# A change to a kernel

A Trainium2 kernel in raw Bass. Each change is traced through the code before it is run; then its result is given, and at the end why.

## The inputs

From the reference program:

~~~python
D_MODEL = 1024
BATCH = 1
SEQ = 1024
DEPTH = 2
DEC_BATCH = 8
DEC_SEQ = 1
PAST_LEN = 1024
PAGE_SIZE = 128
MIX_W = D_MODEL
POOL_W = MIX_W // 2
POOL_WINDOWS = (2, 4, 8, 16)
POOL_GROUPS = len(POOL_WINDOWS)
POOL_GC = POOL_W // POOL_GROUPS
POOL_HIST = max(POOL_WINDOWS) - 1
ATTN_W = MIX_W - POOL_W
HEAD_DIM = 64
VDIM = 2 * HEAD_DIM
N_HEADS = ATTN_W // VDIM
IN_W = POOL_W + 3 * ATTN_W
D_FF = 2816
CONV_W = 3
ROPE_THETA = 10000.0
Q_BLOCK = 128
EPS = 1e-6
kernel_name = "hymba_pool_diffattn_convffn_step"
F32 = jnp.float32
_drawn_inputs = setup_inputs
def setup_inputs(seed: int = 0) -> dict:
    key = jax.random.key(seed)
    ks = jax.random.split(key, 24)
    n = lambda i, shape: jax.random.normal(ks[i], shape, F32)
    n_pages = PAST_LEN // PAGE_SIZE
    n_used = DEC_BATCH * n_pages
    n_pool = n_used + max(1, n_used // 4)
    page_table = jax.random.permutation(ks[0], n_pool)[:n_used].reshape(DEC_BATCH, n_pages).astype(jnp.int32)
    return {
        "x_prompt": n(1, (BATCH, SEQ, D_MODEL)),
        "x_sample": n(2, (DEC_BATCH, DEC_SEQ, D_MODEL)),
        "cache_k": n(3, (DEPTH, n_pool, PAGE_SIZE, N_HEADS, VDIM)),
        "cache_v": n(4, (DEPTH, n_pool, PAGE_SIZE, N_HEADS, VDIM)),
        "state_pool": n(5, (DEPTH, DEC_BATCH, POOL_HIST, POOL_W)),
        "state_conv": n(6, (DEPTH, DEC_BATCH, CONV_W - 1, D_FF)),
        "page_table": page_table,
        "norm1_g": 1.0 + 0.02 * n(7, (DEPTH, D_MODEL)),
        "w_in": n(8, (DEPTH, D_MODEL, IN_W)) * D_MODEL ** -0.5,
        "pool_w": n(9, (DEPTH, POOL_GROUPS, POOL_GC, POOL_GC)) * POOL_GC ** -0.5,
        "pool_scale": 1.0 + 0.1 * n(10, (DEPTH, POOL_W)),
        "lam_q1": 0.1 * n(11, (DEPTH, HEAD_DIM)),
        "lam_k1": 0.1 * n(12, (DEPTH, HEAD_DIM)),
        "lam_q2": 0.1 * n(13, (DEPTH, HEAD_DIM)),
        "lam_k2": 0.1 * n(14, (DEPTH, HEAD_DIM)),
        "subln_g": 1.0 + 0.02 * n(15, (DEPTH, VDIM)),
        "w_out": n(16, (DEPTH, MIX_W, D_MODEL)) * MIX_W ** -0.5,
        "norm2_g": 1.0 + 0.02 * n(17, (DEPTH, D_MODEL)),
        "w_up": n(18, (DEPTH, D_MODEL, 2 * D_FF)) * D_MODEL ** -0.5,
        "conv_w": n(19, (DEPTH, CONV_W, D_FF)) * CONV_W ** -0.5,
        "conv_b": 0.01 * n(20, (DEPTH, D_FF)),
        "w_down": n(21, (DEPTH, D_FF, D_MODEL)) * D_FF ** -0.5,
        "final_g": 1.0 + 0.02 * n(22, (D_MODEL,)),
    }
def setup_inputs(seed=0):
    import zlib
    import numpy as np
    out = dict(_drawn_inputs(seed))
    spreads = {}
    factors = {'subln_g': 4.849, 'conv_b': 21.941, 'final_g': 8.065, 'norm2_g': 2.806}
    for name, (base, spread) in spreads.items():
        noise = np.random.default_rng([zlib.crc32(name.encode()), seed]).standard_normal(out[name].shape)
        drawn = base * np.exp(spread * noise) if base else spread * noise
        out[name] = __import__('jax').numpy.asarray(drawn.astype(out[name].dtype))
    for name, factor in factors.items():
        out[name] = (out[name] * factor).astype(out[name].dtype)
    return out
~~~

## The kernel

This version passes the check below. Parts that the changes do not touch are left out, as marked.

~~~python
import math
from contextlib import ExitStack
import numpy as np
import concourse.bass as bass
from concourse import mybir
F32 = mybir.dt.float32
F32R = mybir.dt.float32r
I32 = mybir.dt.int32
BF16 = mybir.dt.bfloat16
ALU = mybir.AluOpType
ACT = mybir.ActivationFunctionType
AX_X = mybir.AxisListType.X
# ... lines 13 to 28 left out
TW = T // NT
KC = D_MODEL // P
FC = D_FF // P
QT_N = SEQ // P
FP = FC // 2
assert FC == 2 * FP
T_ORDER = (0, 2, 1)
X_FIRST, X_SECOND, X_THIRD = (0, 1, 2), (5, 6, 7, 8), (3, 4)
PAIRS = KC // 2
PARTS = [(a, min(P, TW - a)) for a in range(0, TW, P)]
CONV_TAPS = 3
SLOTS = 3
U_U = 2
def U_K(h):
    return 4 + 3 * h if h else 0
def U_Q(h):
    return 5 + 3 * h if h else 1
def U_V(h):
    return 6 + 3 * h
U_O, U_Z, U_FFN = 16, 24, 25
U_LAYER = U_FFN + 3 * FC
CHUNKS, RAW_CHUNKS, CHUNK_AT = 6, 3, 18
R_LAYER = U_LAYER + RAW_CHUNKS
ORDER = [7, 0, 6, 1, 5, 2, 4, 3]
FILL = [30, 36, 24, 34, 22, 32, 18, 20]
FILL_OUT = [27, 60, 63, 74, 66, 74, 66, 54]
FILL_TAIL = 20
CHUNK_ORDER = (0, 1, 2, 3, 4, 6, 5)
FIRST_OUT = [(0, 0), (0, 1), (0, 2), (1, 0), (1, 1), (1, 2), (0, 3), (0, 4), (1, 3), (0, 5), (0, 6), (1, 4), (1, 5),
# ... lines 58 to 63 stand in the diff
def rounds(i):
    return [list(range(a, min(a + 4, i + 1))) for a in range(0, i + 1, 4)]
def third(s, counts):
    return 0 if counts is FILL_OUT and s == 0 else counts[s] // 3
def slices_in(s, counts, size, part=None):
    a, b = sum(counts[:s]), sum(counts[:s + 1])
    if part == 0:
        b = a + 2 * third(s, counts)
    if part == 1:
        a += 2 * third(s, counts)
    if counts is FILL_OUT and size == SLICE_OUT:
        a, b = (n if n >= 2 * size else 0 for n in (a, b))
    return range(a // size, b // size)
CON = {}
for _name, _width in (("ident", P), ("ones", P), ("causal", P), ("rowsel", 8), ("partsel", 16), ("sign", 2),
                      ("compsel", 2), ("group", 1), ("neghalf", 1), ("eps", 1), ("eps_d", 1),
                      ("poolinv", 4), ("poolhead", 64), ("lam_init", DEPTH), ("idx_at", DEPTH * N_HEADS),
                      ("one_minus", DEPTH), ("cos", T), ("sin", T)):
    _at = sum(w for _, w in CON.values())
    CON[_name] = (_at, _width)
CON_W = sum(w for _, w in CON.values())
CON_SMALL = CON["cos"][0]
PAR = {}
for _name, _n in (("conv_w", CONV_TAPS * FC), ("conv_b", FC), ("norm1_g", KC), ("norm2_g", KC), ("pool_scale", 4),
                  ("subln_g", 1)):
    PAR[_name] = (sum(n for _, n in PAR.values()), _n)
PAR_W = sum(n for _, n in PAR.values())
LAMBDAS = ("lam_q1", "lam_k1", "lam_q2", "lam_k2")
def constants(n_pool):
# ... lines 93 to 123 left out
def hybrid_decoder_kernel(nc, x_prompt, x_sample, cache_k, cache_v, state_pool, state_conv, page_table, w_in, pool_w,
# ... lines 125 to 127 left out
    with ExitStack() as ctx:
# ... lines 129 to 149 left out
        stat = sb("stat", [P, 2, 8])
# ... lines 151 to 238 left out
        mix_hi_done, rms_sum = sem("mix_hi_done"), sem("rms_sum")
# ... lines 240 to 280 left out
        def claim(pe, name, b):
            USE[name] = (b, USES[b])
            if USES[b]:
                pe.wait_ge(bank_free[b], USES[b])
            USES[b] += 1
            return b
# ... lines 287 to 358 left out
        def _(pe):
# ... lines 360 to 363 left out
            def turn_x(t, b):
                claim(pe, ("x", t), b)
# ... lines 366 to 371 left out
            def turn_state(l):
                b = claim(pe, ("state", l), 7)
# ... lines 374 to 392 left out
            def sums(ni, i):
                b = claim(pe, ("sums", ni, i), 6)
# ... lines 395 to 399 left out
            def spread(ni, i):
                b = claim(pe, ("spread", ni, i), 7)
# ... lines 402 to 439 left out
            def in_slice(l, n, t, b):
                claim(pe, ("g", l, n, t), b)
# ... lines 442 to 449 left out
            def last_values(l, n, banks):
# ... lines 451 to 455 left out
                for t, k in first + both + [(NT - 1, k) for k in range(KC - lead, KC)]:
                    if k == 0:
                        to[t] = claim(pe, ("g", l, n, t), next(banks))
# ... lines 459 to 466 left out
            def first_out(l, banks):
                to = {}
                unit_ready(l, U_O)
                for t, n in FIRST_OUT:
                    c = CHUNK_ORDER[n]
                    if n == 0:
                        to[t] = claim(pe, ("g", l, U_O, t), next(banks))
# ... lines 474 to 481 left out
            def out_slice(l, m, t, b):
                claim(pe, ("g", l, U_O + m, t), b)
# ... lines 484 to 504 left out
            def y_part(l, h, banks):
                for t in range(NT):
                    b = claim(pe, ("y", l, h, t), next(banks))
# ... lines 508 to 513 left out
            def turn_k(it, r, b):
                claim(pe, ("kt", it, r), b)
# ... lines 516 to 522 left out
            def small_k(it, b=6):
                claim(pe, ("ks", it), b)
                pe.transpose(bank[0:8, b, 0:P], k_buf[it % 2][:, SEQ:T], ident).then_inc(bank_full[b], 1)
            def small_q(it):
                b = claim(pe, ("qs", it), 6)
                pe.wait_ge(roped, it * 2 + 2)
                pe.transpose(bank[0:8, b, 0:P], q_buf[it % 2][:, SEQ:T], ident).then_inc(bank_full[b], 1)
            def scores(it, s):
                i = ORDER[s]
                q, k = q_buf[it % 2], k_buf[it % 2]
                for c in range(2):
                    claim(pe, ("s", it, s, c), 2 + 2 * c)
# ... lines 535 to 548 left out
            def turn_p(it, s, r):
                b = claim(pe, ("p", it, s, r), 6)
# ... lines 551 to 554 left out
                ins.then_inc(bank_full[b], 1)
            def weigh(it, s):
                b = claim(pe, ("o", it, s), 7)
                i = ORDER[s]
                if s == 0:
                    freed(pe, ("vt", it, 1))
                for r, blocks in enumerate(rounds(i)):
                    freed(pe, ("p", it, s, r))
                    for n, j in enumerate(blocks):
                        ins = pe.matmul(bank[:, b, 0:P], a_T[:, r, n * P:(n + 1) * P], v_tok[:, j, :],
                                        start=(j == 0), stop=(j == i))
                ins.then_inc(bank_full[b], 1)
            def turn_out(it, n, b=6):
                claim(pe, ("to", it, n), b)
                if n == QT_N:
                    freed(pe, ("so", it))
                    pe.transpose(bank[:, b, 0:8], o_norm8, ident[0:8, 0:8]).then_inc(bank_full[b], 1)
                else:
                    freed(pe, ("o", it, n))
                    pe.transpose(bank[:, b, 0:P], o_norm, ident).then_inc(bank_full[b], 1)
            def turn_v(it, r, b):
                claim(pe, ("vt", it, r), b)
                l, h = it // N_HEADS, it % N_HEADS
                if r == 0:
                    freed(pe, ("g", l, U_V(h), NT - 1))
                for a in range(4):
                    i = 4 * r + a
                    ins = pe.transpose(bank[:, b, a * P:(a + 1) * P], v_T[:, i * P:(i + 1) * P], ident)
                ins.then_inc(bank_full[b], 1)
# ... lines 584 to 591 stand in the diff
                b = claim(pe, ("sl", it), 6)
                pe.wait_ge(qk_done, it + 1)
                pe.matmul(bank[:, b, 16:32], ones, comp8, start=True, stop=True)
                pe.wait_ge(soft_diag_done, it + 1)
                pe.matmul(bank[:, b, 0:16], ones[0:16, :], soft_diag, start=True, stop=True
                          ).then_inc(bank_full[b], 1)
            def spread_sums(it):
                b = claim(pe, ("sw", it), 7)
                pe.wait_ge(soft_sum_done, it + 1)
                pe.matmul(bank[:, b, 0:16], ones, soft_sum, start=True, stop=True).then_inc(bank_full[b], 1)
            def sample_values(it, half):
                b = claim(pe, ("sv", it, half), 6)
                if half == 0:
                    freed(pe, ("sw", it))
                for j in range(4):
                    page_landed(pe, it, DEC_BATCH + 4 * half + j)
                for t in range(RUN):
                    for j in range(4):
                        at = 4 * half + j
                        ins = pe.matmul(bank[32 * j:32 * j + 1, b, 0:P], wts[:, t, at:at + 1], page[:, j, t, :],
                                        start=(t == 0), stop=(t == RUN - 1))
                ins.then_inc(bank_full[b], 1)
            def sample_out(it, b):
                claim(pe, ("so", it), b)
                sel = c_("partsel")
                freed(pe, ("sv", it, 1))
                pe.matmul(bank[0:8, b, 0:P], sel[:, 0:8], parts_a, start=True, stop=False)
                pe.matmul(bank[0:8, b, 0:P], sel[:, 8:16], parts_b[:, :], start=False, stop=False)
                freed(pe, ("vs", it))
                pe.wait_ge(diag8_done, it + 1)
                pe.matmul(bank[0:8, b, 0:P], diag8, v_dup[:, :], start=False, stop=True).then_inc(bank_full[b], 1)
            def z_tile(l, i):
                for j in range(PAIRS):
                    b = claim(pe, ("z", l, i, j), (1, 4)[j % 2])
# ... lines 626 to 634 left out
            for l in range(DEPTH):
# ... lines 636 to 639 left out
                def u_out(j, i):
# ... lines 641 to 643 left out
                    b = claim(pe, ("g", l, j, T_ORDER[i]), next(banks))
# ... lines 645 to 657 left out
                b = claim(pe, ("rsv", l), 6)
# ... lines 659 to 670 left out
                small_q(it)
                small_k(it)
                for b in (3, 5):
                    idle(pe, b)
                scores(it, 0)
                take(values, SLICE)
                y_part(l, 3, iter((1, 6, 7)))
                take(values, SLICE)
                b = claim(pe, ("ut", l), 6)
                for h in range(N_HEADS):
                    ins = pe.transpose(bank[0:POOL_HIST, b, h * P:(h + 1) * P], utail[:, h, 0:POOL_HIST], ident)
                ins.then_inc(bank_full[b], 1)
                b = claim(pe, ("us", l), 0)
                for h in range(N_HEADS):
                    ins = pe.transpose(bank[0:8, b, h * P:(h + 1) * P], utail[:, h, POOL_HIST:POOL_HIST + 8], ident)
                ins.then_inc(bank_full[b], 1)
                banks = ring((0, 1))
                for h in range(N_HEADS):
                    it = l * N_HEADS + h
                    final = h == N_HEADS - 1
                    if final:
                        items = [("out", m, t) for m in range(KC) for t in range(NT)]
                        fill = slices(l, [("first", 0, 0)] + items[2:], banks)
                        counts = FILL_OUT
                    else:
                        items = [("in", u(h + 1), t) for u in (U_K, U_Q, U_V) for t in range(NT)]
                        if h == N_HEADS - 2:
                            items[7:] = [("values", U_V(h + 1), 0)]
                        fill = slices(l, items, banks)
# ... lines 700 to 706 stand in the diff
                            scores(it, s + 1)
                        elif not final:
                            scores(it + 1, 0)
                        if final and s == 0:
                            take(fill, 6)
                            turn_p(it, s, 0)
                            turn_v(it, 0, 5)
                            turn_v(it, 1, 3)
                            take(fill, 6)
                            turn_out(it - 1, QT_N - 1, 7)
                            turn_p(it, s, 1)
                            take(fill, 6)
                            small_v(it, 5)
                            turn_out(it - 1, QT_N, 3)
                            take(fill, 9)
                            weigh(it, s)
                            continue
                        turn_p(it, s, 0)
                        take(fill, part)
                        if s == 7 and not final:
                            small_q(it + 1)
                        if len(rounds(ORDER[s])) > 1:
                            turn_p(it, s, 1)
                        left = counts[s] - 2 * part
                        def some(n):
                            nonlocal left
                            n = 0 if final else n
                            take(fill, n)
                            left -= n
                        take(fill, part)
# ... lines 737 to 744 stand in the diff
                            some(2 if h else 0)
                            turn_v(it, 0, 5)
                            turn_v(it, 1, 3)
                            some(2)
                            small_v(it)
                            if h:
                                some(2)
                                turn_out(it - 1, QT_N, 5)
                        if s == 4:
                            if final:
# ... lines 755 to 761 stand in the diff
                                turn_k(it + 1, 0, 6)
                            take(fill, left - 4)
                            left = 4
                            if not final:
                                turn_k(it + 1, 1, 7)
                            sample_values(it, 0)
                        if s == 7:
                            if not final:
                                small_k(it + 1, 7)
                                some(left - 2)
                            else:
                                take(fill, 8)
# ... lines 774 to 779 stand in the diff
                            sample_out(it, next(banks))
                        weigh(it, s)
                it = l * N_HEADS + N_HEADS - 1
                take(fill, FILL_TAIL)
                turn_out(it, QT_N)
                z_tile(l, 0)
                turn_out(it, QT_N - 1)
                freed(pe, ("to", it, QT_N))
                z_tile(l, 1)
                freed(pe, ("to", it, QT_N - 1))
                z_tile(l, 2)
                ni = 2 * l + 1
                def wait_group(u, i=0):
                    if not (isinstance(u[1], int) and u[1] == 0):
                        pe.wait_ge(fg_free[u[0]], u[1])
                def up_out(j, i):
                    u = ffn_use(l, 0, j - 1)
                    if i == 0:
                        idle(pe, 2 * j)
                        wait_group(u)
                    if i == 1 and j == 0:
                        for b in (1, 4):
                            idle(pe, b)
                    return bank[:, 3 * u[0] + T_ORDER[i], 0:TW], (fg_full[u[0]] if i == NT - 1 else None)
                two_by_tile(ni, l, (U_FFN, U_FFN + 1), up_out)
                def up_unit(u, n, i=0, between=None):
                    unit_ready(l, n, i * 6)
                    wait_group(u)
                    for k in range(KC):
# ... lines 809 to 815 left out
                def turn_conv_state():
                    b = claim(pe, ("cst", l), 6)
# ... lines 818 to 823 left out
                def turn_kept():
                    b = claim(pe, ("kept", l), 7)
# ... lines 826 to 900 left out
                def tokens_into(i, n):
                    t = i * len(PARTS) + n
                    b = claim(pe, ("out", i, n), (4, 6, 4, 6, 4, 6, 4, 0, 6)[t])
# ... lines 904 to 1165 left out
        def _(pool):
# ... lines 1167 to 1182 left out
            def rms(it, n):
# ... lines 1184 to 1186 left out
                else:
                    pool.wait_ge(eps_done, it * QT_N + n + 1)
                    ss, eps = stat[:, n % 2, 6:7], stat[:, n % 2, 3:4]
# ... lines 1190 to 1216 left out
            for l in range(DEPTH):
# ... lines 1218 to 1233 left out
                for h in range(N_HEADS):
                    it = l * N_HEADS + h
                    final = h == N_HEADS - 1
                    for s in range(QT_N):
                        if s >= 1:
                            rms(it, s - 1)
                        elif h:
                            rms(it - 1, QT_N - 1)
                            rms(it - 1, QT_N)
                            if final:
                                for n in range(4):
                                    load(it, n)
                        if s == (1 if final else 0):
                            for n in range(4):
                                k_product(it, n)
                        if s == 1:
                            if final:
# ... lines 1251 to 1253 left out
                            if not final:
# ... lines 1255 to 1267 left out
                        if s == 5:
                            if not final:
# ... lines 1270 to 1275 left out
                        if s == 7 and not final:
# ... lines 1277 to 1280 left out
                        if final:
# ... lines 1282 to 1312 left out
        def _(act):
            class Steps:
# ... lines 1315 to 1320 left out
                def then(self, ins):
# ... lines 1322 to 1428 left out
            def exps(it, s):
# ... lines 1430 to 1434 left out
                st = stat[:, s % 2, :]
                act.wait_ge(att_bias, it * 2 * QT_N + 2 * s + 1)
                act.activation(probs[s % 2][:, 0:width], flat(b0)[:, 0:width], ACT.Exp, bias=st[:, 0:1], scale=-1.0,
                               accum_out=st[:, 4:5]).then_inc(bank_free[b0], 1)
                act.wait_ge(att_bias, it * 2 * QT_N + 2 * s + 2)
                act.activation(flat(b1)[:, 0:width], flat(b1)[:, 0:width], ACT.Exp, bias=st[:, 1:2], scale=-1.0,
                               accum_out=st[:, 5:6]).then_inc(exp1_done, 1)
            def square(it, n):
# ... lines 1443 to 1445 left out
                else:
                    b = full(act, ("o", it, n))
                    act.activation(junk, bank[:, b, 0:P], ACT.Square, accum_out=stat[:, n % 2, 6:7]
# ... lines 1449 to 1453 left out
            def take_out(it, n):
                l, h = it // N_HEADS, it % N_HEADS
                at, width = block_of(n)
                b = full(act, ("to", it, n))
                gain = p_at("subln_g", l, 0)
                if h == N_HEADS - 1:
                    act.activation(act_hi[:, KC - 1, at:at + width], bank[:, b, 0:width], ACT.Copy, scale=gain
                                   ).then_inc(mix_hi_done, 1)
                else:
                    act.activation(q_buf[it % 2][:, at:at + width], bank[:, b, 0:width], ACT.Copy, scale=gain
                                   ).then_inc(bank_free[b], 1)
# ... lines 1465 to 1491 left out
            for l in range(DEPTH):
# ... lines 1493 to 1543 left out
                take_v(it, 1)
                take_y(l, 3)
                take_v(it, 2)
                take_u_rows(l)
                for h in range(N_HEADS):
                    it = l * N_HEADS + h
                    final = h == N_HEADS - 1
                    for s in range(QT_N):
                        after = (it, s + 1) if s + 1 < QT_N else (it + 1, 0)
                        if s == 5:
                            soft_exps(it)
                        if s >= 1:
                            square(it, s - 1)
                        elif h:
                            square(it - 1, QT_N - 1)
                            square(it - 1, QT_N)
                        if h == N_HEADS - 2 and s == 7:
                            chunk_high(l, 0)
                            chunk_high(l, 1)
                        take_p(it, s, 0)
                        if s == 7 and not final:
                            take_small_q(it + 1)
                        if s + 1 < QT_N or not final:
                            exps(*after)
                        if len(rounds(ORDER[s])) > 1:
                            take_p(it, s, 1)
                        if not final:
                            for n in slices_in(s, FILL, SLICE, 0):
                                if h < N_HEADS - 2 or n < 7:
# ... lines 1573 to 1580 stand in the diff
                            take_v(it + 1, NT - 2)
                        if final and s == 0:
                            chunk_high(l, 4)
                        if s == 0:
                            take_small_v(it)
                            if h:
                                take_out(it - 1, QT_N)
                            if final:
                                chunk_high(l, 6)
                                chunk_high(l, 5)
                            split_hi(l, U_V(h + 1))
                        if s == 5:
                            if not final:
                                take_k_tok(it + 1)
                            take_values(it, 0)
                        if s == 7:
                            if not final:
                                take_small_k(it + 1)
                            if h == N_HEADS - 2:
                                chunk_high(l, 2)
                            take_values(it, 1)
                        if final:
                            for n in slices_in(s, FILL_OUT, NT * SLICE_OUT):
                                split_hi(l, U_O + SLOTS + n)
                        else:
                            for n in slices_in(s, FILL, SLICE, 1):
                                if h < N_HEADS - 2 or n < 7:
# ... lines 1608 to 1613 stand in the diff
                square(it, QT_N)
                square(it, QT_N - 1)
                for n in range(sum(FILL_OUT) // (NT * SLICE_OUT), KC):
                    split_hi(l, U_O + SLOTS + n)
                take_out(it, QT_N)
                def added_z(i, j):
                    if i == 0 and j == PAIRS - 1:
                        take_out(it, QT_N - 1)
                    freed(act, ("z", l, i, j))
                norm_steps = norm(2 * l + 1, lambda k: p_at("norm2_g", l, k), added_z, lambda: None, lambda: None)
                next(norm_steps)
                split_hi(l, U_FFN + 2)
                next(norm_steps)
                act.activation(small[:, 44:45], ones[:, 0:1], ACT.Silu)
                b = full(act, ("cst", l))
                act.activation(conv_st, bank[:, b, 0:16 * FC], ACT.Copy).then_inc(bank_free[b], 1)
                next(norm_steps, None)
                def split_ffn(j, i, last_use):
                    r = raw_of(l, U_FFN + j)
                    landed(act, r, 2 * i)
                    f_full(act, last_use)
                    act.activation(w_hi[:, slot_of(l, U_FFN + j), :], w_raw[:, r % SLOTS, 0:1024], ACT.Copy
                                   ).then_inc(w_hi_done, 1)
                def conv(c, u):
                    if isinstance(c, int) and c == 0:
                        act.wait_ge(ext0_done, 2 * (l + 1))
                    else:
                        f_freed(act, u)
                    act.activation(conv_c, ext[:, 2:1050], ACT.Identity, bias=p_at("conv_b", l, c),
# ... lines 1643 to 1729 left out
        def _(dve):
            class Steps:
# ... lines 1732 to 1737 left out
                def then(self, ins):
# ... lines 1739 to 1755 left out
            def page_rows():
# ... lines 1757 to 1759 left out
                step.then(dve.tensor_copy(page_f, pages[:, :]))
                step.then(dve.tensor_scalar(page_f, page_f, float(GROUPS), c_("group"), ALU.mult, ALU.add))
                step.then(dve.tensor_tensor(idx_f, page_f[:, None, :].broadcast_to([P, DEPTH * N_HEADS, DEC_BATCH]),
# ... lines 1763 to 1770 left out
            def lambda_sums():
                dve.wait_ge(lam_in_s, 16)
                for n in range(2):
                    step.then(dve.tensor_tensor(lam_in[:, 2 * n, :], lam_in[:, 2 * n, :], lam_in[:, 2 * n + 1, :],
                                                ALU.mult))
                step.then(dve.tensor_reduce(lam[:, 0:2], lam_in[:, 0, :].rearrange("p (l d) -> p l d", l=DEPTH),
# ... lines 1777 to 1790 left out
            def lambdas_ready():
                dve.wait_ge(lam_exp, 1)
                step.then(dve.tensor_tensor(lam[:, 0:2], lam[:, 4:6], lam[:, 6:8], ALU.subtract))
                step.then(dve.tensor_tensor(lam[:, 0:2], lam[:, 0:2], c_("lam_init"), ALU.add))
# ... lines 1795 to 1801 left out
            def norm(ni, gains, add_pair, between=None):
# ... lines 1803 to 1809 left out
                def branch(i, n):
# ... lines 1811 to 1815 left out
                    ins = dve.tensor_tensor(sq[:, 0:width], sq[:, 0:width], sq[:, width:2 * width], ALU.add)
# ... lines 1817 to 1874 left out
            def rope_q_sum(it):
# ... lines 1876 to 1878 left out
                step.then(dve.tensor_tensor(qk8, q[:, SEQ:T], k_buf[it % 2][:, SEQ:T], ALU.mult))
# ... lines 1880 to 1882 left out
            def pooled(l):
# ... lines 1884 to 1908 left out
                def pool(h):
# ... lines 1910 to 1916 left out
                    for k in range(h + 1):
                        back, lo = 1 << k, (2 << k) - 1
                        dst = (pool_a, pool_b)[k % 2]
                        step.then(dve.tensor_tensor(dst[:, lo:1167], src[:, lo - back:1167 - back], src[:, lo:1167],
# ... lines 1921 to 1924 left out
                        dve.wait_ge(k_out_s, 16 * (l * N_HEADS + 1))
                    step(dve.scalar_tensor_tensor(out=d[:, 0:SEQ], in0=src[:, 15:15 + SEQ], scalar=c_at("poolinv", h),
                                                  in1=ue[:, 15:15 + SEQ], op0=ALU.mult, op1=ALU.subtract))
                    step.then(dve.scalar_tensor_tensor(out=d[:, SEQ:T], in0=src[:, 1039 + 15:1167:16],
                                                       scalar=c_at("poolinv", h), in1=ue[:, 1039 + 15:1167:16],
                                                       op0=ALU.mult, op1=ALU.subtract))
                    step.then(dve.tensor_tensor(d[:, 0:16], src[:, 15:31], c_at("poolhead", h * 16, 16), ALU.mult))
                    dve.tensor_tensor(d[:, 0:16], d[:, 0:16], ue[:, 15:31], ALU.subtract).then_inc(d_done, 1)
                everything = (0, 1, 2)
                take_u(0, everything)
                pool(0)
                take_u(1, everything)
                pool(1)
                take_u(2, everything)
                pool(2)
                take_u(3, everything)
                pool(3)
            def scale_rope(l):
                for i in range(NT):
                    freed(dve, ("spread", 2 * l, i))
                dve.wait_ge(rope_in, 16 * (l + 1))
                step(dve.tensor_tensor(cos, cos, rb, ALU.mult))
                step(dve.tensor_tensor(sin, sin, rb, ALU.mult))
                step(dve.tensor_copy(rb16[:, 0:8], rb[:, SEQ:T]))
                step(dve.tensor_copy(rb16[:, 8:16], rb[:, SEQ:T]))
                dve.wait_ge(dve_step, step.n)
            def maxima(it, s):
                width = (ORDER[s] + 1) * P
                for c in range(2):
                    b = full(dve, ("s", it, s, c))
                    dve.tensor_reduce(stat[:, s % 2, c:c + 1], flat(b)[:, 0:width], AX_X, ALU.min
                                      ).then_inc(att_bias, 1)
            def combine(it, s):
                width = (ORDER[s] + 1) * P
                st = stat[:, s % 2, :]
                freed(dve, ("s", it, s, 0))
                dve.wait_ge(exp1_done, it * QT_N + s + 1)
                step.then(dve.reciprocal(st[:, 7:8], st[:, 5:6]))
                step.then(dve.tensor_scalar(st[:, 7:8], st[:, 7:8], st[:, 4:5], neg_lam[it // N_HEADS], ALU.mult,
                                            ALU.mult))
                b = USE["s", it, s, 1][0]
                pr = probs[s % 2][:, 0:width]
                dve.scalar_tensor_tensor(out=pr, in0=flat(b)[:, 0:width], scalar=st[:, 7:8], in1=pr, op0=ALU.mult,
                                         op1=ALU.add).then_inc(bank_free[b], 1)
                dve.tensor_scalar(st[:, 3:4], st[:, 4:5], VDIM * EPS, st[:, 4:5], ALU.mult, ALU.mult
                                  ).then_inc(eps_done, 1)
            def normalise(it, n):
                dve.wait_ge(att_rms, it * (QT_N + 1) + turn_of(it, n) + 1)
                if n == QT_N:
                    b = USE["so", it][0]
                    dve.tensor_scalar(o_norm8, bank[0:8, b, 0:P], ss8, None, ALU.mult).then_inc(bank_free[b], 1)
                else:
                    b = USE["o", it, n][0]
                    dve.tensor_scalar(o_norm, bank[:, b, 0:P], stat[:, n % 2, 6:7], None, ALU.mult
                                      ).then_inc(bank_free[b], 1)
            def mix_low(l, n):
                at, width = block_of(n)
                dve.wait_ge(mix_hi_done, l * (QT_N + 1) + turn_of(N_HEADS - 1, n) + 1)
                b = USE["to", l * N_HEADS + N_HEADS - 1, n][0]
                dve.scalar_tensor_tensor(out=act_lo[:, KC - 1, at:at + width], in0=bank[:, b, 0:width],
                                         scalar=p_at("subln_g", l, 0),
                                         in1=act_hi[:, KC - 1, at:at + width].bitcast(F32),
                                         op0=ALU.mult, op1=ALU.subtract).then_inc(bank_free[b], 1)
            def k_sum(it, b):
                dve.wait_ge(k_mul, it * DEC_BATCH + b + 1)
                src = page[:, b % 4, :, :].rearrange("p j (c d) -> p j c d", c=2)
                dve.tensor_reduce(s_score[:, :, b, :].rearrange("p c j -> p j c"), src, AX_X, ALU.add
                                  ).then_inc(k_red, 1)
            def take_v(it, r):
                if r == 0:
                    if it:
                        dve.wait_ge(v_out_s, 16 * it)
                    if it % N_HEADS == 0:
                        dve.wait_ge(y_spilled[0], 16 * (it // N_HEADS + 1))
                b = full(dve, ("vt", it, r))
                dve.tensor_tensor(v_tok[:, 4 * r:4 * r + 4, :], bank[:, b, :].rearrange("p (a b) -> p a b", a=4),
# ... lines 2001 to 2006 left out
            def soft_least(it):
                b = full(dve, ("sm", it))
                dve.tensor_reduce(soft_row, bank[0:16, b, 0:P], AX_X, ALU.min).then_inc(bank_free[b], 1)
                freed(dve, ("sm", it))
                dve.tensor_scalar(soft_diag, ident[0:16, 0:16], soft_row, None, ALU.mult).then_inc(soft_diag_done, 1)
            def soft_shift(it):
                b = full(dve, ("sl", it))
                past, least = bank[:, b, 0:16], bank[:, b, 32:48]
                step.then(dve.tensor_copy(soft_own, bank[:, b, 16:32]))
                step.then(dve.tensor_tensor(least, past, soft_own, ALU.min))
                step.then(dve.tensor_tensor(soft.rearrange("p c b j -> p (c b) j")[:, :, 0:RUN],
                                       s_score.rearrange("p c b j -> p (c b) j"),
                                       least.rearrange("p (n a) -> p n a", a=1).broadcast_to([P, 16, RUN]),
                                       ALU.subtract))
                dve.tensor_tensor(soft.rearrange("p c b j -> p (c b) j")[:, :, RUN], soft_own, least,
                                  ALU.subtract).then_inc(bank_free[b], 1)
# ... lines 2023 to 2026 left out
            def soft_weights(it):
# ... lines 2028 to 2031 left out
                step.then(dve.tensor_tensor(total, total, soft.rearrange("p c b j -> p (c b) j")[:, :, RUN], ALU.add))
                step.then(dve.reciprocal(bank[:, b, 16:32], total))
                step.then(dve.tensor_scalar(bank[:, b, 24:32], bank[:, b, 24:32], neg_lam[l], None, ALU.mult))
                step(dve.tensor_tensor(second.rearrange("p j b -> p b j"), soft[:, 1, :, :],
                                       ratio[:, 1].broadcast_to([P, 8, RUN + 1]), ALU.mult))
                step.then(dve.tensor_tensor(wts.rearrange("p j b -> p b j"), soft[:, 0, :, :],
# ... lines 2038 to 2042 left out
                m, t = divmod(n, NT)
                b = full(dve, ("g", l, U_O + m, t))
                rows = resid[:, m, cols(t)]
                dve.tensor_tensor(rows, bank[:, b, 0:TW], rows, ALU.add).then_inc(bank_free[b], 1)
            def chunk_low(l, c):
                dve.wait_ge(chunk_hi, l * (CHUNKS + 1) + CHUNK_ORDER.index(c) + 1)
                dve.tensor_tensor(act_lo[:, c, :], chunk_buf(l, c), act_hi[:, c, :].bitcast(F32), ALU.subtract
                                  ).then_inc(chunk_lo, 1)
            for l in range(DEPTH):
                def add_down(i, j):
                    if l:
                        u = end_use(l - 1, i, j)
                        f_full(dve, u)
                        rows = resid[:, 2 * j:2 * j + 2, tile_of(i)]
                        dve.tensor_tensor(rows, pair(l - 1, u[0]), rows, ALU.add).then_inc(fg_free[u[0]], 1)
                for _ in norm(2 * l, lambda k: p_at("norm1_g", l, k), add_down, None if l else between_first):
                    if l == 0:
                        lambdas_ready()
                it = l * N_HEADS
                scale_rope(l)
                rope_k(it)
                rope_q_parts(it)
                rope_q_sum(it)
                pooled(l)
                maxima(it, 0)
                combine(it, 0)
                for h in range(N_HEADS):
                    it = l * N_HEADS + h
                    final = h == N_HEADS - 1
# ... lines 2072 to 2077 stand in the diff
                            maxima(*after)
                        if final and s == 0:
                            chunk_low(l, 2)
# ... lines 2081 to 2087 stand in the diff
                        if h == N_HEADS - 2 and s == 7:
                            chunk_low(l, 1)
                        if final and s == 0:
                            take_v(it, 0)
                            take_v(it, 1)
                        if final and s == 1:
                            add_out(l, 0)
# ... lines 2095 to 2100 stand in the diff
                        if final and s >= 1:
                            for n in slices_in(s, FILL_OUT, SLICE_OUT, 0):
                                if n >= 2:
                                    add_out(l, n)
                        if s == 5:
                            soft_weights(it)
                        if final and s >= 1:
                            mix_low(l, s - 1)
                        if final and s == 0:
                            for c in (3, 4, 6, 5):
                                chunk_low(l, c)
                        for b in ((), (0, 1, 2, 3), (4, 5), (6, 7))[s] if final and s < 4 else KEYS_IN[s]:
                            k_sum(it, b)
                        if s == 3:
# ... lines 2115 to 2123 stand in the diff
                        elif s == 5:
                            rope_q_parts(it + 1)
                            rope_q_sum(it + 1)
                it = l * N_HEADS + N_HEADS - 1
                normalise(it, QT_N)
                normalise(it, QT_N - 1)
                for n in range(sum(FILL_OUT) // SLICE_OUT, KC * NT):
                    add_out(l, n)
                mix_low(l, QT_N)
                def add_z(i, j):
                    if i == 1 and j == 0:
                        mix_low(l, QT_N - 1)
                    b = full(dve, ("z", l, i, j))
                    rows = resid[:, 2 * j:2 * j + 2, tile_of(i)]
                    dve.tensor_tensor(rows, bank[:, b:b + 2, 0:TW], rows, ALU.add).then_inc(bank_free[b], 1)
                u0 = ffn_use(l, 0, -1)
                samples = ext[:, 1026:1050].rearrange("p (b j) -> p b j", b=8)
                for _ in norm(2 * l + 1, lambda k: p_at("norm2_g", l, k), add_z):
                    step(dve.memset(ext[:, 0:2], 0.0))
                    f_full(dve, u0)
                    g = grp(u0[0])
                    step(dve.tensor_copy(ext[:, 2:2 + 2 * TW].rearrange("p (a b) -> p a b", a=2), g[:, 0:2, :]))
                    step(dve.tensor_copy(ext[:, 2 + 2 * TW:2 + SEQ], g[:, 2, 0:TW - 8]))
                    dve.tensor_copy(samples[:, :, 2], g[:, 2, TW - 8:TW]).then_inc(fg_free[u0[0]], 1)
                def take_a(c, u):
                    rows = ext[:, 1026:1050].rearrange("p (b j) -> p b j", b=8)
                    dve.wait_ge(rows_kept, l * FC + c)
                    dve.tensor_copy(rows[:, :, 0:2], conv_st[:, sl(16 * c, 16)].rearrange("p (b j) -> p b j", b=8)
                                    ).then_inc(ext_done, 1)
# ... lines 2153 to 2289 left out
~~~

## The check

Each version is built for the chip and then run in the instruction-level simulator with its race detector on. The run must end, and the outputs must be finite and agree with the reference within bounds. A version can fail by a data race, a semaphore race, a deadlock, NaN or inf, wrong values, a read of memory that it has not written, or a refusal by the build. The simulator fills memory that was never written with NaN and refuses most reads of bytes that still belong to an earlier tile.

## Change 1, to the kernel above

~~~diff
--- before.py
+++ after.py
@@ -58,6 +58,7 @@
              (1, 6)]
 KEYS_IN = [(0, 1), (2, 3), (4, 5), (6, 7), (), (), (), ()]
 AHEAD = [4, 0, 0, 0, 0, 0, 6, 0]
+LATE = (1, 2, 3, 4)
 SLICE, SLICE_OUT = 3 * KC, 3 * (KC - 1)
 assert sum(FILL) == 9 * SLICE and sum(FILL_OUT) + FILL_TAIL == KC * NT * SLICE_OUT
 RING_U = (2, 5, 0, 3, 1, 4)
@@ -584,8 +585,8 @@
             def small_v(it, b=6):
                 claim(pe, ("vs", it), b)
                 pe.transpose(bank[0:8, b, 0:P], v_T[:, SEQ:T], ident).then_inc(bank_full[b], 1)
-            def turn_minima(it):
-                b = claim(pe, ("sm", it), 6)
+            def turn_minima(it, b):
+                claim(pe, ("sm", it), b)
                 pe.wait_ge(soft_min_done, it + 1)
                 pe.transpose(bank[0:16, b, 0:P], soft_min, ident).then_inc(bank_full[b], 1)
             def spread_minima(it):
@@ -700,7 +701,7 @@
                         counts = FILL
                     for s in range(QT_N):
                         part = third(s, counts)
-                        if s == 1:
+                        if s == 1 or (s == 5 and not final):
                             for b in (3, 5):
                                 idle(pe, b)
                         if s + 1 < QT_N:
@@ -737,8 +738,12 @@
                         some(AHEAD[s])
                         if s == 5:
                             spread_sums(it)
+                        late = not final and s in LATE
+                        if s == 7:
+                            some(3)
                         if s >= 1:
-                            turn_out(it, s - 1)
+                            if not late:
+                                turn_out(it, s - 1)
                         elif h:
                             turn_out(it - 1, QT_N - 1)
                         if s == 0:
@@ -755,7 +760,7 @@
                                 take(fill, 6)
                                 left -= 6
                             some(3)
-                            turn_minima(it)
+                            turn_minima(it, 6 if final else 5)
                         if s == 5:
                             if not final:
                                 some(3)
@@ -774,6 +779,8 @@
                                 left -= 8
                             sample_values(it, 1)
                         take(fill, left)
+                        if late:
+                            turn_out(it, s - 1, 3 if s == 4 else 6)
                         if s == 4:
                             spread_minima(it)
                         if s == 7:
@@ -1573,8 +1580,10 @@
                                     (take_k, take_q, take_v)[n // NT](it + 1, n % NT)
                         if final and s == 0:
                             chunk_high(l, 3)
+                        late = not final and s in LATE
                         if s >= 1:
-                            take_out(it, s - 1)
+                            if not late:
+                                take_out(it, s - 1)
                         elif h:
                             take_out(it - 1, QT_N - 1)
                         if h == N_HEADS - 2 and s == 7:
@@ -1608,6 +1617,8 @@
                                     (take_k, take_q, take_v)[n // NT](it + 1, n % NT)
                             if h == N_HEADS - 2 and s == 7:
                                 take_v(it + 1, NT - 1)
+                            if late:
+                                take_out(it, s - 1)
                             if s in (3, 6):
                                 split_hi(l, (U_K, U_Q)[s // 6](h + 2))
                 it = l * N_HEADS + N_HEADS - 1
@@ -2072,6 +2083,9 @@
                     for s in range(QT_N):
                         after = (it, s + 1) if s + 1 < QT_N else (it + 1, 0)
                         follows = s + 1 < QT_N or not final
+                        ahead, behind = s == QT_N - 1 and not final, s == 1 and not final
+                        if ahead:
+                            normalise(it, s - 1)
                         if h == N_HEADS - 2 and s == 7:
                             chunk_low(l, 0)
                         if follows:
@@ -2081,7 +2095,8 @@
                         if s == 5:
                             soft_sums(it)
                         if s >= 1:
-                            normalise(it, s - 1)
+                            if not ahead and not behind:
+                                normalise(it, s - 1)
                         elif h:
                             normalise(it - 1, QT_N - 1)
                             normalise(it - 1, QT_N)
@@ -2095,6 +2110,8 @@
                             add_out(l, 1)
                         if follows:
                             combine(*after)
+                        if behind:
+                            normalise(it, s - 1)
                         if s == 0 and not final:
                             take_v(it, 0)
                             take_v(it, 1)
@@ -2115,9 +2132,9 @@
                             soft_minima(it)
                         if s == 4:
                             soft_least(it)
+                            soft_shift(it)
                             if not final:
                                 rope_k(it + 1)
-                            soft_shift(it)
                         if final:
                             for n in slices_in(s, FILL_OUT, SLICE_OUT, 1):
                                 add_out(l, n)
~~~

### Trace

1. The diff, in order.
 - `LATE = (1, 2, 3, 4)` is a new constant.
 - `turn_minima` takes its bank from the caller.
 - PE also idles banks 3 and 5 at s=5 when not final.
 - PE skips `turn_out(it, s - 1)` at s=1..4 (not final) and adds `some(3)` at s=7.
 - `turn_minima` uses bank 5 when not final, otherwise 6.
 - PE issues the late `turn_out` after `take(fill, left)`, in bank 3 at s=4 and bank 6 otherwise.
 - ACT moves `take_out(it, s - 1)` after the second set of slices for the same s.
 - DVE moves `normalise(it, 6)` ahead of the maxima at s=7.
 - DVE moves `normalise(it, 0)` behind `combine(it, 2)` at s=1. This touches `stat` and bank 7.
 - DVE runs `soft_shift` before `rope_k`.

2. Bank footprint. `ORDER = [7, 0, 6, 1, 5, 2, 4, 3]` gives score widths of 1024, 128, 896, 256, 768, 384, 640 and 512 columns. Even tiles fill banks 2-3 and 4-5; odd tiles fill only 2 and 4. Is bank 5 still holding scores at s=4? PE first issues `scores(it, 5)`, whose `claim(pe, ("s", it, s, c), 2 + 2 * c)` waits until banks 2 and 4 were released for tile 4. Those releases cover the two-bank views: the c=0 exp of tile 4 reads banks 2-3, and `combine(it, 4)` reads banks 4-5. Tile 5 is 384 columns wide and leaves 3 and 5 alone. `turn_minima(it, 5)` and the late `turn_out(it, 3, 3)` therefore land in drained banks.

3. Reuse afterwards. `scores(it, 6)` at s=5 writes banks 3 and 5 without claiming them. The new `s == 5 and not final` arm idles both first: bank 5 is released by `soft_least` and bank 3 by `take_out(it, 3)`. In the final head neither bank is borrowed at s=4, because `late` is false and the minima go to 6. This closes.

4. Names and counts. `full` and `freed` work from the name that PE claimed, so moving a bank moves the consumer's wait. `soft_least` uses `b = full(dve, ("sm", it))`, and `take_out` uses `full(act, ("to", it, n))`. The late `turn_out` calls `claim(pe, ("to", it, n), b)`, so the new bank is recorded for both.

5. Can the late order on PE and ACT deadlock? At s=1, PE runs scores 2, P turns, all the fill, `turn_out(it, 0)`, then `weigh(it, 1)`. ACT runs square 0, `take_p`, `exps(it, 2)`, slices, then `take_out(it, 0)`. Cumulative FILL is 30, 66, 90, 124, 146, against a slice of 24, so ACT takes slices 1, 2, 3-4 and 5 at s=1..4, each finished by PE before its late turn. Bank 6 is next claimed at s=2 by `turn_p`, after ACT's `take_out`. At s=4, `spread_minima` waits for bank 6's previous user and `soft_diag_done`; `soft_least` precedes `soft_shift` on DVE, and `normalise(it, 3)` is earlier still. On the printed lines no cycle appears.

6. `ahead` at s=7: `normalise(it, 6)` waits for `att_rms`, which follows `square(it, 6)` on `weigh(it, 6)`, issued at the end of PE's s=6. It needs nothing from `maxima(it + 1, 0)`. It reads slot 0, column 6, while those maxima write slot 0, columns 0 and 1. It closes.

7. `behind` at s=1: which `stat` columns are shared? Slot `n % 2` is 0 for n=0 and for tile 2. `normalise(it, 0)` reads `stat[:, n % 2, 6:7]`, column 6. `combine(it, 2)` writes columns 7 and 3 of slot 0: `dve.tensor_scalar(st[:, 3:4], st[:, 4:5], VDIM * EPS, ...)`. DVE's own read of column 6 is disjoint from these. Column 6 is next written by `square(it, 2)`, after `weigh(it, 2)`, whose bank 7 claim lies behind `normalise(it, 0)`.

8. Who else reads column 3? Pool does, in `rms(it, n)`: `pool.wait_ge(eps_done, it * QT_N + n + 1)` followed by `ss, eps = stat[:, n % 2, 6:7], stat[:, n % 2, 3:4]`. The eps for tile 0 is slot 0, column 3, the very bytes that `combine(it, 2)` overwrites. The `eps_done` wait orders the read after `combine(it, 0)`; it sets no upper limit.

9. What held the overwrite back before? At s=1 DVE ran `normalise(it, 0)`, whose `dve.wait_ge(att_rms, ...)` waits for Pool's result for tile 0, and only then `combine(it, 2)`. That wait placed Pool's read of column 3 before DVE's rewrite. The moved call puts the wait after the rewrite. At other s the pair stays: at s=2 `normalise(it, 1)` still precedes `combine(it, 3)`.

10. Does another chain close it? `combine(it, 2)` waits for `("s", it, 2, 0)` to be freed and for `exp1_done >= it * 8 + 3`, both from ACT's `exps(it, 2)`. ACT reaches that after `square(it, 0)` and `take_p(it, 1, 0)`; the square feeds `rms(it, 0)` but does not wait for it. `exps(it, 2)` waits on `att_bias` from `maxima(it, 2)`, which waits on PE's scores. `turn_p(it, 1, 0)` rests on `combine(it, 1)`. PE's first need of `normalise(it, 0)` in s=1 is the late `turn_out` and then `weigh(it, 1)`, both after `scores(it, 2)` and the P turns. DVE's `k_sum` calls at s=0 wait for key products 0 and 1; Pool issues those in s=0, ahead of `rms(it, 0)` in s=1. No printed line leads from Pool's read to DVE's write. A few leading lines of `exps` and `square` are left out; nothing printed makes either wait for Pool's rms.

11. Numbers for it=0. Pool may run `rms(0, 0)` once `eps_done >= 1` and square 0 is finished. DVE needs only tile 2's exps, then writes column 3 and takes `eps_done` to 3. If Pool is late it reads tile 2's epsilon. The Trainium skill's overview says engines are independent and synchronise only through semaphores; here none stands between the read and the write. The same gap occurs for every non-final head.

12. Weighing. Banks 3 and 5 and the late turns are covered by claims and idles, and no cycle was found. The fault is the WAR on `stat[:, 0, 3:4]`, between Pool's `rms(it, 0)` and DVE's `combine(it, 2)`. In time Pool probably reads first, so values might survive, but the pair is unordered and first met in head 0 at s=1. The forecast is that the race detector reports a data race there.

Verdict before the run: it fails with a data race (chance of passing: 8 in 100).

### Result

The version failed with a data race.

~~~text
RaceCondition: Single-core race (core 0)
WRITE(stat_58) without proper synchronization with prior op READ(stat_58) which is Pool instruction #28, but this WRITE is only synchronized with Pool instructions through #25.
Prior Instruction I-10783 :  PL TensorTensor wait:S[att_eps]>=1 out=[dt.float32@stat_58_set+6:[[16, 128], [1, 1]]] in=[dt.float32@stat_58_set+6:[[16, 128], [1, 1]], dt.float32@stat_58_set+3:[[16, 128], [1, 1]]] op=AluOpType.add  update:S[rms_sum]++1
Current Instruction I-14424 : DVE TensorScalarPtr out=[dt.float32@stat_58_set+3:[[16, 128], [1, 1]]] in=[dt.float32@stat_58_set+4:[[16, 128], [1, 1]], 0.000128, dt.float32@stat_58_set+4:[[16, 128], [1, 1]]] op0=AluOpType.mult reverse0=False op1=AluOpType.mult reverse1=False apply_transpose=False is_tensor_scalar_addr=False is_scalar_tensor_tensor=False is_tensor_tensor_scan=False negate_second_output=False  update:S[att_eps]++1
~~~

## Trying a fix

Steps 8 and 9 found it: Pool's add on `stat_58_set+3`, instruction #28, waits `att_eps>=1`, so it is `rms(0, 0)`; DVE's write of that column in `combine(0, 2)` is synchronized only through #25. The write needs the `att_rms` wait that `behind` moved past it.

~~~diff
--- before.py
+++ after.py
@@ -1978,4 +1978,6 @@
                 dve.scalar_tensor_tensor(out=pr, in0=flat(b)[:, 0:width], scalar=st[:, 7:8], in1=pr, op0=ALU.mult,
                                          op1=ALU.add).then_inc(bank_free[b], 1)
+                if s == 2:
+                    dve.wait_ge(att_rms, it * (QT_N + 1) + turn_of(it, 0) + 1)
                 dve.tensor_scalar(st[:, 3:4], st[:, 4:5], VDIM * EPS, st[:, 4:5], ALU.mult, ALU.mult
                                   ).then_inc(eps_done, 1)
~~~

The added wait uses the count of `normalise(it, 0)`, so Pool's read of column 3 precedes its rewrite, while `normalise(it, 0)` stays behind `combine`. Other tiles keep an earlier `normalise` before their write. Deadlock is unlikely: `square(it, 0)` and Pool's rms need nothing from this write, and the kernel before waited even earlier. The main remaining risk is a hidden second fault in the moved banks or the `soft_shift` order, whose helpers are partly left out. Chance of passing: 85 in 100.

The patched version passed the check.

The run confirms the added `att_rms` wait in the simulator; the patched version was not run on a chip. It cures the fault: tile 0's statistic is complete before the epsilon column is rewritten. In the final head `normalise(it, 0)` has already waited for the same count, so the wait there is redundant. `normalise(it, 0)` stays behind `combine(it, 2)`; only the epsilon write gives up its early start.

## Why change 1 failed

A wait for at least a count fixes the earliest read, not the latest: `eps_done` lets Pool read column 3, and something else must hold back its next writer. Before the change, the `att_rms` wait inside `normalise(it, 0)` did that. The rule comes from the code and the message; the Trainium skill's big-picture page adds that engines order themselves only through semaphores. On a chip a late Pool would take tile 2's epsilon; this was not run.

The trace in hindsight. The trace's forecast was right, and for the reported cause. Steps 8 to 10 decided it: Pool's read of column 3, the lost wait, and the search for another chain. Recounted, `eps_done` reaches 3 with `combine(0, 2)`, and the slice ranges of step 5 hold. Step 9's link from `att_rms` back to Pool's read, and step 10's leading lines of `exps` and `square`, rested on left-out lines; the message and the passing run bear them out. The patched version keeps the late turns, the borrowed banks 3 and 5, the `ahead` and `behind` calls and the `soft_shift` order, which settles steps 2 to 6 for the simulator only.

To carry over. When a call that contains a wait moves behind another call on the same engine, list the bytes that the overtaking calls read and write, and find what still orders them against other engines' writes of those bytes and, for the bytes they write, other engines' reads. Here the wait served a read of column 3 that the moved call itself never touches.
